# A change to a kernel

A Trainium2 kernel in raw Bass. Each change is traced through the code before it is run; then its result is given, and at the end why.

## The inputs

From the reference program:

~~~python
D_MODEL = 1024
BATCH = 1
SEQ = 256
DEPTH = 2
DEC_BATCH = 1
DEC_SEQ = 256
PAST_LEN = 128
N_EVEN = (DEPTH + 1) // 2
N_ODD = DEPTH // 2
ALPHA = (2.0 * DEPTH) ** 0.25
BETA = (8.0 * DEPTH) ** -0.25
LN_EPS = 1e-5
D_FF = 2816
CONV_W = 4
CONV_PAD_LEFT = 2
ML_WIDTH = D_MODEL
ML_HEADS = 4
ML_DH = ML_WIDTH // ML_HEADS
ML_QKV_BLOCK = 4
ML_NBLK = ML_WIDTH // ML_QKV_BLOCK
ML_CHUNK = 128
LRU_WIDTH = D_MODEL
LRU_BLOCKS = 16
LRU_BDIM = LRU_WIDTH // LRU_BLOCKS
LRU_C = 8.0
HG_HEADS = 8
HG_DH = 128
HG_WIDTH = HG_HEADS * HG_DH
HG_CHUNK = 16
RET_HEADS = 4
RET_DK = 256
RET_DV = 256
RET_QK_WIDTH = RET_HEADS * RET_DK
RET_WIDTH = RET_HEADS * RET_DV
RET_CHUNK = 128
ROPE_BASE = 10000.0
EVEN_SIZES = [ML_WIDTH, ML_WIDTH, LRU_WIDTH, LRU_WIDTH]
ODD_SIZES = [HG_WIDTH] * 5 + [RET_QK_WIDTH, RET_QK_WIDTH, RET_WIDTH, RET_WIDTH]
EVEN_IN = sum(EVEN_SIZES)
ODD_IN = sum(ODD_SIZES)
kernel_name = 'hybrid_bidir_mlstm_rglru_hgrn2_retnet_encoder'
~~~

The reference program's inputs, by name, type and shape:

~~~text
x_prompt: float32 [1, 256, 1024]
x_sample: float32 [1, 256, 1024]
ffn_a_w_in: float32 [2, 1024, 5632]
ffn_a_w_out: float32 [2, 2816, 1024]
ffn_b_w_in: float32 [2, 1024, 5632]
ffn_b_w_out: float32 [2, 2816, 1024]
ln_g: float32 [2, 3, 1024]
ln_b: float32 [2, 3, 1024]
ev_w_in: float32 [1, 1024, 4096]
ev_w_out: float32 [1, 2048, 1024]
ml_conv_w: float32 [1, 4, 1024]
ml_conv_b: float32 [1, 1024]
ml_wq: float32 [1, 256, 4, 4]
ml_wk: float32 [1, 256, 4, 4]
ml_wv: float32 [1, 256, 4, 4]
ml_w_ig: float32 [1, 2, 3072, 4]
ml_b_ig: float32 [1, 2, 4]
ml_w_fg: float32 [1, 2, 3072, 4]
ml_b_fg: float32 [1, 2, 4]
ml_norm_g: float32 [1, 1024]
lru_conv_w: float32 [1, 4, 1024]
lru_conv_b: float32 [1, 1024]
lru_w_a: float32 [1, 2, 16, 64, 64]
lru_b_a: float32 [1, 2, 1024]
lru_w_x: float32 [1, 2, 16, 64, 64]
lru_b_x: float32 [1, 2, 1024]
lru_lambda: float32 [1, 2, 1024]
od_w_in: float32 [1, 1024, 9216]
od_w_out: float32 [1, 2048, 1024]
hg_lb_logits: float32 [2, 1024]
hg_norm_g: float32 [1, 1024]
ret_norm_g: float32 [1, 1024]
~~~

## The kernel

This version passes the check below. Parts that the changes do not touch are left out, as marked.

~~~python
from contextlib import ExitStack
import concourse.bass as bass
import numpy as np
from concourse import mybir
F32 = mybir.dt.float32
F32R = mybir.dt.float32r
U8 = mybir.dt.uint8
ALU = mybir.AluOpType
ACT = mybir.ActivationFunctionType
P = 128
SEQS, L = 2, 256
T = SEQS * L
SB = L // P
NB = SEQS * SB
D = 1024
KD = D // P
FF = 2816
FT = FF // P
KH = FT // 2
DEPTH = 2
ALPHA = (2.0 * DEPTH) ** 0.25
EPS = 1e-5
IN_SLOTS, OUT_SLOTS = 2 * FT, 2 * KD
EV_SLOTS, OD_SLOTS = 5 * KD, 10 * KD
NH = 4
HT = 2
HG = 8
LEVELS = 7
BY_ACT = (0, 1, 3, 4, 6, 7)
LOW_DVE = (4, 7)
PAD = 3
VEC = {}
for _name, _n in (("ln_g", 6 * KD), ("ln_b", 6 * KD), ("ml_cw", 4 * KD), ("ml_cb", KD), ("ml_g", KD),
                  ("lru_cw", 4 * KD), ("lru_cb", KD), ("b_a", 2 * KD), ("b_x", 2 * KD), ("lam", 2 * KD),
                  ("lb", 2 * KD), ("hg_g", KD), ("ret_g", KD)):
    VEC[_name] = sum(n for _, n in VEC.values()), _n
NV = sum(n for _, n in VEC.values())
CON = {}
for _name, _n in (("ident", P), ("mean_d", P), ("mean_256", P), ("mean_128", P), ("ones", P),
                  ("tri", 2 * L), ("bd", 32)):
    CON[_name] = sum(n for _, n in CON.values()), _n
NC = sum(n for _, n in CON.values())
NO = 2 * L + NH * 3 * P
def build(nc, a):
    off = [(nc.sbuf_base + 63) // 64 * 64]
    def at(name, shape, dt, where):
        return nc.alloc_sbuf_tensor_at(name, shape, dt, offset=where)
    def size(shape, dt):
        n = 1
        for s in shape[1:]:
            n *= s
        return (n * (1 if dt == U8 else 4) + 31) // 32 * 32
    def sb(name, shape, dt=F32, area=off):
        t = at("sb_" + name, shape, dt, area[0])
        area[0] += size(shape, dt)
        assert area[0] <= nc.sbuf_usable_end, (name, area[0], nc.sbuf_usable_end)
        return t
# ... lines 58 to 61 left out
    xh = sb("xh", [P, KD, T], F32R)
# ... lines 63 to 73 left out
    lb = sb("lb", [P, 3, KD])
    gT = sb("gT", [P, 2, NB, NH])
    odd_area = [off[0]]
    odc = sb("odc", [P, NO], F32, odd_area)
    ev_area = [off[0]]
    negM = sb("negM", [NH, 2, T], F32, ev_area)
    thr = sb("thr", [NH, 2, T], F32, ev_area)
    free = (max(odd_area[0], ev_area[0]) + 511) // 512 * 512
    fa = [free]
    hh = sb("hh", [P, FT, T], F32R, fa)
    hl = sb("hl", [P, FT, T], F32R, fa)
    sg = sb("sg", [P, 2, T], F32, fa)
    hf = sb("hf", [P, 2, T], F32, fa)
    lt = at("sb_lt", [P, 4, T], F32, fa[0] - 4 * T * 4)
    mask_f = at("sb_mask_f", [P, LEVELS, P], F32, fa[0] - LEVELS * P * 4)
    ma = [free]
    yhA = sb("yhA", [P, KD, T], F32R, ma)
    ylA = sb("ylA", [P, KD, T], F32R, ma)
    yB = ma[0]
    yhB = sb("yhB", [P, KD, T], F32R, ma)
    ylB = sb("ylB", [P, KD, T], F32R, ma)
    q_all = at("sb_q_all", [P, KD, T], F32, free)
    k_all = at("sb_k_all", [P, KD, T], F32, free + KD * T * 4)
    tmp = ma[0]
    va = [tmp]
    vT = sb("vT", [P, NB, D], F32, va)
    e0 = [ev_area[0] - 4 * T * 4]
    cc = sb("cc", [P, T], F32, e0)
    cv = sb("cv", [P, SEQS, L], F32, e0)
    vf = sb("vf", [P, T], F32, e0)
    bd = sb("bd", [P, 3, P], F32, e0)
# ... lines 105 to 130 left out
    TA = sb("TA", [P, 3, T], F32, ha)
    TB = sb("TB", [P, 3, T // 2], F32, ha)
    Lo = sb("Lo", [P, 2, T], F32, ha)
    Up = sb("Up", [P, 2, T], F32, ha)
    KQ = sb("KQ", [P, 2, 2, T], F32, ha)
# ... lines 136 to 154 left out
    def cn(name):
        o, n = CON[name]
        return con[:, o:o + n]
    def vc(name, i, n=1):
        return vec[:, bass.ds(VEC[name][0] + i, n)]
    ident, tri = cn("ident"), cn("tri")
    cos, sin = odc[:, 0:L], odc[:, L:2 * L]
    def seqs(ap):
        return ap.rearrange("p (s t) -> p s t", s=SEQS)
    def blocks(ap):
        return ap.rearrange("p (b t) -> p b t", b=NB)
    def halves(ap, B):
        v = ap.rearrange("p r (n two b) -> p r n two b", two=2, b=B)
        return v[:, :, :, 0, :], v[:, :, :, 1, :]
    def spread(ap, B):
        return ap[:, :, :, None].to_broadcast([P, 2, T // (2 * B), B])
    with ExitStack() as ctx:
        ps = ctx.enter_context(nc.psum_tensor("ps", [P, 8, T], F32))
        def sem(name):
            return ctx.enter_context(nc.semaphore("s_" + name))
        const_in, odd_in, out_done = sem("const_in"), sem("odd_in"), sem("out_done")
        x_in = [sem(f"x_in{k}") for k in range(KD)]
        raw_in, bd_in = [sem("raw_in0"), sem("raw_in1")], sem("bd_in")
        hi_done, lo_done, w_used = sem("hi_done"), sem("lo_done"), sem("w_used")
        prep_d, prep_a = sem("prep_d"), sem("prep_a")
        step_done = sem("step_done")
        y_done, mean_mm, sum_done, sq_done = sem("y_done"), sem("mean_mm"), sem("sum_done"), sem("sq_done")
        var_mm, var_in, rstd_done = sem("var_mm"), sem("var_in"), sem("rstd_done")
        msq_done, sub_done = sem("msq_done"), sem("sub_done")
        x_dve, x_act, xh_done, xl_pool, xl_dve = (sem(n) for n in ("x_dve", "x_act", "xh_done", "xl_pool", "xl_dve"))
        scaled = sem("scaled")
        silu_done, glu_done, h_done = sem("silu_done"), sem("glu_done"), sem("h_done")
        um_zero, u_ev, c_lin, c_done, bd_done = sem("um_zero"), sem("u_ev"), sem("c_lin"), sem("c_done"), sem("bd_done")
        q_mm, k_mm, v_mm, q_ev, k_ev, v_ev = (sem(n) for n in ("q_mm", "k_mm", "v_mm", "q_ev", "k_ev", "v_ev"))
        vt_mm, vt_ev, gates_mm, gtok_ev, rows_mm = (sem(n) for n in ("vt_mm", "vt_ev", "gates_mm", "gtok_ev", "rows_mm"))
        rows_a, g_done, marg_done, thr_done, gT_mm, gT_ev = (
            sem(n) for n in ("rows_a", "g_done", "marg_done", "thr_done", "gT_mm", "gT_ev"))
        mb_mm, part_in, qk_mm, t_done, e_done, s_done = (
            sem(n) for n in ("mb_mm", "part_in", "qk_mm", "t_done", "e_done", "s_done"))
        den_mm, abs_done, dmax_done, att_done, z_done = (
            sem(n) for n in ("den_mm", "abs_done", "dmax_done", "att_done", "z_done"))
        pv_mm, hv_done, hmean_mm, hcen_done, hsq_done = (
            sem(n) for n in ("pv_mm", "hv_done", "hmean_mm", "hcen_done", "hsq_done"))
        hvar_mm, hvar_in, hrstd_done = sem("hvar_mm"), sem("hvar_in"), sem("hrstd_done")
# ... lines 199 to 215 left out
        stages = []
# ... lines 217 to 219 left out
        MIX_EVEN, MIX_ODD = NH + KD, HG + NH
        EV_U, EV_M, EV_G = (lambda t: 3 * t), (lambda t: 3 * t + 1), (lambda t: 3 * t + 2)
        EV_Z = {(0, 0): 24, (0, 1): 25, (1, 0): 30, (1, 1): 31, (2, 0): 34, (2, 1): 35, (3, 0): 36, (3, 1): 37}
        ROW_BANKS = (3, 4, 5, 7)
        LRU_BANKS, QKV_BANKS = (5, 3, 4, 7), (1, 0, 5)
        EV_F = (26, 27, 28, 29, 32, 33, 38, 39)
        OD_R = 5 + 7 * HG - 1
        def od_slot(h, j):
            return 5 + 7 * h + j
        def od_next(h, k):
            return od_slot(h, (0, 2, 4, 5, 6)[k])
        def od_ret(r, m):
            return OD_R + 6 * r + m
        class Slot:
            def __init__(self, n0, i, per, j):
                self.half, self.par = n0 // 2 + (per // 2) * i + j // 2, j % 2
                self.n = 2 * self.half + self.par
        block = ctx.enter_context(nc.Block())
        @block.sync
        def _(sync):
            def load(src, kt, sl):
                sync.wait_ge(hi_done, sl.n + 1)
                sync.wait_ge(lo_done, sl.n + 1)
                sync.dma_start(raw[:, sl.par, 0:kt * P], src).then_inc(raw_in[sl.par], 16)
            def stream(w, first, n, kt, n0, begun=False):
                if begun:
                    load(slot_of(w, first + 1), kt, Slot(n0, 0, 2, 1))
                with sync.Fori(int(begun), n // 2) as i:
                    for j in range(2):
                        load(slot_of(w, first + 2 * i + j), kt, Slot(n0, i, 2, j))
            def slot_of(w, n):
                return w[bass.ds(n, 1), :, :].rearrange("a p c -> (a p) c")
            load(slot_of(a["w_in"], 0), KD, Slot(0, 0, 2, 0))
            for k in range(KD):
                sync.dma_start(x[:, k, :], a["x_in"][k, :, :]).then_inc(x_in[k], 16)
            for kind, n0, fi in stages:
                if kind == "ffn":
                    stream(a["w_in"], fi * IN_SLOTS, IN_SLOTS, KD, n0, begun=n0 == 0)
                    stream(a["w_out"], fi * OUT_SLOTS, OUT_SLOTS, KH, n0 + IN_SLOTS)
                elif kind == "even":
                    for t in range(KD):
                        for j in (EV_U(t), EV_M(t), EV_G(t)):
                            load(slot_of(a["w_ev"], j), KD, Slot(n0, 0, 2, j))
                        if t == 0:
                            sync.wait_ge(lzero, 1)
                        else:
                            sync.wait_ge(lg_mm, 4 * t)
                        for b in range(2):
                            sync.dma_start(lbd[64 * b:64 * b + 64, :, 64 * b:64 * b + 64],
                                           a["w_lru"][2 * t + b, :, :, :].rearrange(
                                               "c g d -> c g d")).then_inc(bd_in, 16)
                    stream(a["w_ev"], 3 * KD, 2 * KD, KD, n0 + 3 * KD)
                    stream(a["w_evo"], 0, KD, KD, n0 + EV_SLOTS)
                else:
                    sync.wait_ge(mix_done, MIX_EVEN)
                    sync.dma_start(odc[:], a["odc"]).then_inc(odd_in, 16)
                    stream(a["w_od"], 0, OD_SLOTS, KD, n0)
                    stream(a["w_odo"], 0, KD, KD, n0 + OD_SLOTS)
            for k in range(KD):
                by_act = sum(m <= k for m in BY_ACT)
                if k in BY_ACT:
                    sync.wait_ge(x_act, len(BY_ACT) * (len(stages) - 1) + by_act)
                else:
                    sync.wait_ge(x_dve, (KD - len(BY_ACT)) * (len(stages) - 1) + k + 1 - by_act)
                sync.dma_start(a["out"][k, :, :], x[:, k, :]).then_inc(out_done, 16)
            sync.wait_ge(out_done, 16 * KD)
        @block.gpsimd
        def _(pool):
            pool.sem_inc(lo_done, 2)
            for t, name in ((con, "con"), (vec, "vec"), (mask_f, "pmask"), (w4, "w4"), (wg, "wg"), (gb, "gb"), (sel, "sel")):
                pool.dma_start(t[:], a[name]).then_inc(const_in, 16)
            def lo(kt, sl):
                pool.wait_ge(hi_done, sl.n + 3)
                n = kt * P
                pool.tensor_tensor(wl[:, sl.par, 0:n], raw[:, sl.par, 0:n], wh[:, sl.par, 0:n].bitcast(F32),
                                   ALU.subtract).then_inc(lo_done, 1)
            def los(n, kt, n0, last, begun=False):
                if begun:
                    lo(kt, Slot(n0, 0, 2, 2))
                with pool.Fori(int(begun), n // 2 - 1) as i:
                    for j in range(1, 3):
                        lo(kt, Slot(n0, i, 2, j))
                lo(kt, Slot(n0, n // 2 - 1, 2, 1))
                if last:
                    lo(last, Slot(n0, n // 2 - 1, 2, 2))
            def low_of_x(n):
                for k in range(KD):
                    if k not in LOW_DVE:
                        pool.wait_ge(xh_done, KD * n + k + 1)
                        pool.tensor_tensor(xl[:, k, :], x[:, k, :], xh[:, k, :].bitcast(F32),
                                           ALU.subtract).then_inc(xl_pool, 1)
            lo(KD, Slot(0, 0, 2, 0))
            low_of_x(0)
            lo(KD, Slot(0, 0, 2, 1))
            for st, (kind, n0, fi) in enumerate(stages):
                more = st < len(stages) - 1
                if kind == "ffn":
                    los(IN_SLOTS, KD, n0, KH, begun=True)
                    los(OUT_SLOTS, KH, n0 + IN_SLOTS, KD if more else 0)
                elif kind == "even":
                    los(EV_SLOTS, KD, n0, KD, begun=True)
                    los(KD, KD, n0 + EV_SLOTS, KD if more else 0)
                else:
                    los(OD_SLOTS, KD, n0, KD, begun=True)
                    los(KD, KD, n0 + OD_SLOTS, KD if more else 0)
                if more:
                    lo(KD, Slot(stages[st + 1][1], 0, 2, 1))
                    low_of_x(st + 1)
        @block.tensor
        def _(pe):
            pe.sem_inc(w_used, 2)
            def proj(bank, kt, sl, rh, rl, start=True, stop=True, ks=None):
                first, end = ks or (0, kt)
                if first == 0:
                    pe.wait_ge(hi_done, sl.n + 3)
                    pe.wait_ge(lo_done, sl.n + 3)
                out = ps[:, bank, :]
                for k in range(first, end):
                    w_h, w_l = (w[:, sl.par, k * P:k * P + P] for w in (wh, wl))
                    pe.matmul(out, w_h, rh(k), start=start and k == 0, stop=False)
                    pe.matmul(out, w_l, rh(k), start=False, stop=False)
                    mm = pe.matmul(out, w_h, rl(k), start=False, stop=stop and k == kt - 1)
                if end == kt:
                    mm.then_inc(w_used, 1)
            def of_x(bank, sl, fresh=None, ks=None):
                def x_h(k):
                    if fresh is not None:
                        pe.wait_ge(xh_done, KD * fresh + k + 1)
                    return xh[:, k, :]
                def x_l(k):
                    if fresh is not None:
                        s, n = (xl_dve, LOW_DVE) if k in LOW_DVE else (xl_pool, tuple(set(range(KD)) - set(LOW_DVE)))
                        pe.wait_ge(s, len(n) * fresh + sum(m <= k for m in n))
                    return xl[:, k, :]
                proj(bank, KD, sl, x_h, x_l, ks=ks)
            def ffn_in(fi, n0, st):
                with pe.Fori(0, FT // 2) as i:
                    for b in range(2):
                        pe.wait_ge(glu_done, FT * fi + 2 * i + b + 1)
                        of_x(2 * b, Slot(n0, i, 4, 2 * b), st if b == 0 else None)
                        of_x(2 * b + 1, Slot(n0, i, 4, 2 * b + 1))
            def out_phase(ln, n0, kt, parts, second_half=None):
# ... lines 362 to 385 left out
                pe.matmul(ps[:, 6, :], cn("mean_d"), lt[:, 0, :], start=True, stop=False)
                pe.wait_ge(sq_done, (KD - 1) * ln + KD - 2)
                pe.matmul(ps[:, 7, :], cn("mean_d"), lt[:, 1, :], start=True, stop=False)
                pe.wait_ge(y_done, KD * (ln + 1) + 2)
                pe.matmul(ps[:, 6, :], cn("mean_d"), x[:, KD - 1, :], start=False, stop=True).then_inc(mean_mm, 1)
                pe.wait_ge(sq_done, (KD - 1) * (ln + 1))
                pe.matmul(ps[:, 7, :], cn("mean_d"), lt[:, 2, :], start=False, stop=True).then_inc(var_mm, 1)
            def head_mean(c, bank, src, banked):
                pe.wait_ge(hv_done, c + 1)
                banked()
                for z in range(HT):
                    mm = pe.matmul(ps[:, bank, :], cn("mean_256"), src[:, z, :], start=z == 0, stop=z == HT - 1)
                mm.then_inc(hmean_mm, 1)
            def head_var(c, bank, src):
                pe.wait_ge(hsq_done, c + 1)
                for z in range(HT):
                    mm = pe.matmul(ps[:, bank, :], cn("mean_256"), src(z), start=z == 0, stop=z == HT - 1)
                mm.then_inc(hvar_mm, 1)
            def even(n0, st):
                def sl(j):
                    return Slot(n0, 0, 2, j)
# ... lines 407 to 468 left out
                def keys_queries(h):
                    for q in range(SEQS):
                        for sb_ in range(SB):
                            for z in range(HT):
                                o = q * L + sb_ * P
                                mm = pe.matmul(ps[:, 6 + q, sb_ * L:(sb_ + 1) * L], k_all[:, HT * h + z, o:o + P],
                                               q_all[:, HT * h + z, q * L:(q + 1) * L],
                                               start=z == 0, stop=z == HT - 1)
                    mm.then_inc(qk_mm, 1)
                def early_out(f, bank):
                    def y_b(k):
                        if f == 0 and k in (0, KD - 1):
                            pe.wait_ge(mix_done, KD - (k == 0))
                        return yhB[:, k, :]
                    proj(bank, KD, sl(EV_F[f]), y_b, lambda k: ylB[:, k, :])
# ... lines 484 to 558 left out
                def sl(j):
                    return Slot(n0, 0, 2, j)
                for m in range(5):
                    of_x(m, sl(m), st if m == 0 else None)
                def turn_i(h):
                    pe.wait_ge(a_i, h + 1)
                    for b_ in range(NB):
                        mm = pe.transpose(ps[:, 3, b_ * P:(b_ + 1) * P], hi_[:, b_ * P:(b_ + 1) * P], ident)
                    mm.then_inc(a_vt_mm, 1)
                def variance(h):
                    pe.wait_ge(a_sq, h + 1)
                    pe.matmul(ps[:, 3 if h < HG - 1 else 6, :], cn("mean_128"), hsq[:], start=True,
                              stop=True).then_inc(a_var, 1)
                def mix(h):
                    last = h == HG - 1
                    def nxt(k, *ks):
                        of_x(k, sl(od_next(h, k)), ks=ks or None)
                    def value(*ks):
                        of_x(4, sl(od_slot(h, 1)), ks=ks)
                    def gate(*ks):
                        of_x(3, sl(od_slot(h, 3)), ks=ks)
                    def turn_v():
                        pe.wait_ge(rv_ev, h + 1)
                        for b_ in range(NB):
                            mm = pe.transpose(ps[:, 4, b_ * P:(b_ + 1) * P], rv[:, b_ * P:(b_ + 1) * P], ident)
                        mm.then_inc(rvt_mm, 1)
# ... lines 585 to 666 left out
                def early_out(r, z):
                    proj(z, KD, sl(od_ret(r, 4 + z) if r < NH - 1 else od_ret(r, z)),
                         lambda k: yhA[:, k, :], lambda k: ylA[:, k, :])
                def scores(r, bank):
                    for q in range(SEQS):
                        for sb_ in range(SB):
                            for z in range(HT):
                                o = q * L + sb_ * P
                                mm = pe.matmul(ps[:, bank + q, sb_ * L:(sb_ + 1) * L], rk[:, r % 2, z, o:o + P],
                                               rq[:, r % 2, z, q * L:(q + 1) * L], start=z == 0, stop=z == HT - 1)
                    mm.then_inc(rqk_mm, 1)
                def values(r, bank):
                    pe.wait_ge(ratt_done, r + 1)
                    for z in range(HT):
                        for q in range(SEQS):
                            for sb_ in range(SB):
                                mm = pe.matmul(ps[:, bank + z, q * L:(q + 1) * L], vst[:, HT * r + z, q * SB + sb_, :],
                                               ratt[:, q, sb_, :], start=sb_ == 0, stop=sb_ == SB - 1)
                    mm.then_inc(pv_mm, 1)
                def squares(r):
                    head_var(NH + r, 7, lambda z: rq[:, r % 2, z, :])
# ... lines 688 to 745 left out
                    def y(fresh):
                        def tile(k):
                            if fresh and k in (0, KD - HT):
                                pe.wait_ge(mix_done, mixed - (k == 0))
                            return y_h[:, k, :]
                        return tile
# ... lines 752 to 757 left out
        def _(act):
            def split(kt, sl):
                act.wait_ge(raw_in[sl.par], 16 * (sl.half + 1))
                act.wait_ge(w_used, sl.n + 1)
                act.activation(wh[:, sl.par, 0:kt * P], raw[:, sl.par, 0:kt * P], ACT.Copy).then_inc(hi_done, 1)
            def ln_and_exp():
                act.preload_act_table_set("natural_log_exp_and_others")
            def used(sl):
                act.wait_ge(w_used, sl.n + 3)
            def ffn(fi, n0, nxt):
                def tile(i, b, after, begun=False):
                    if not begun:
                        split(KD, Slot(n0, i, 4, 2 * b + 1))
                    split(after, Slot(n0, i, 4, 2 * b + 2))
                    used(Slot(n0, i, 4, 2 * b))
                    act.wait_ge(glu_done, FT * fi + 2 * i + b + 1)
                    act.activation(sg[:, b, :], ps[:, 2 * b, :], ACT.Silu).then_inc(silu_done, 1)
# ... lines 775 to 780 left out
                tile(FT // 2 - 1, 1, KH)
                out_splits(n0 + IN_SLOTS, KH, nxt)
            def out_splits(n0, kt, nxt, n=OUT_SLOTS):
                with act.Fori(0, n // 2 - 1) as i:
                    split(kt, Slot(n0, i, 2, 1))
                    split(kt, Slot(n0, i, 2, 2))
                split(kt, Slot(n0, n // 2 - 1, 2, 1))
                if nxt:
                    split(KD, Slot(n0, n // 2 - 1, 2, 2))
            def layer_norm(ln):
                ln_and_exp()
                if ln < len(stages) - 1:
                    split(KD, Slot(stages[ln + 1][1], 0, 2, 1))
                act.wait_ge(mean_mm, 2 * ln + 2)
                act.activation(lt[:, 0, :], ps[:, 6, :], ACT.Square).then_inc(msq_done, 1)
                act.wait_ge(var_in, ln + 1)
                act.activation(lt[:, 1, :], lt[:, 3, :], ACT.Ln).then_inc(rstd_done, 1)
                act.wait_ge(rstd_done, 2 * ln + 1)
                act.activation(ps[:, 7, :], lt[:, 1, :], ACT.Exp, scale=-0.5).then_inc(rstd_done, 1)
                for k in range(KD):
                    if k in BY_ACT:
                        act.wait_ge(scaled, KD * ln + k + 1)
                        act.activation(x[:, k, :], x[:, k, :], ACT.Identity,
                                       bias=vc("ln_b", ln * KD + k)).then_inc(x_act, 1)
                    if ln < len(stages) - 1:
                        if k in BY_ACT:
                            act.wait_ge(x_act, len(BY_ACT) * ln + sum(m <= k for m in BY_ACT))
                        else:
                            act.wait_ge(x_dve, (KD - len(BY_ACT)) * ln + sum(m not in BY_ACT for m in range(k + 1)))
                        act.activation(xh[:, k, :], x[:, k, :], ACT.Copy).then_inc(xh_done, 1)
            def head_square(c, src, dst):
                act.wait_ge(hcen_done, c + 1)
                act.activation(dst, src[:], ACT.Square).then_inc(hsq_done, 1)
            def head_rstd(c, r):
                ln_and_exp()
                act.wait_ge(hvar_in, c + 1)
                act.activation(r, r, ACT.Ln).then_inc(hrstd_done, 1)
                act.wait_ge(hrstd_done, 2 * c + 1)
                act.activation(r, r, ACT.Exp, scale=-0.5).then_inc(hrstd_done, 1)
            def even(n0):
                def sl(j):
                    return Slot(n0, 0, 2, j)
                def v_turned(m):
                    act.wait_ge(vt_mm, m + 1)
                    act.activation(vT[:, :, m * P:(m + 1) * P], blocks(ps[:, 7, :]), ACT.Copy).then_inc(vt_ev, 1)
                def decay_root(t):
                    act.wait_ge(lw_done, 2 * t + 2)
                    act.activation(th[:, 0, :, :], th[:, 0, :, :], ACT.Sqrt, scale=0.25).then_inc(lsq_done, 1)
                def gelu(t):
                    used(sl(EV_G(t)))
                    act.activation(lgl[:], ps[:, 2, :], ACT.Gelu_apprx_tanh).then_inc(gelu_done, 1)
                def decay(t):
                    act.wait_ge(lt_done, 4 * t + 2)
                    for d in range(2):
                        act.activation(la[:, d, :], th[:, 0, d, :], ACT.Exp,
                                       scale=sp[:, 1, d * KD + t:d * KD + t + 1],
                                       bias=sp[:, 1, d * KD + t:d * KD + t + 1]).then_inc(la_done, 1)
                    act.wait_ge(la_done, 2 * t + 2)
                    for d in range(2):
                        act.activation(th[:, 0, d, :], th[:, 0, d, :], ACT.Tanh,
                                       scale=sp[:, 2, d * KD + t:d * KD + t + 1],
                                       bias=sp[:, 2, d * KD + t:d * KD + t + 1]).then_inc(lw_done, 1)
                for t in range(KD):
                    used(sl(EV_U(t)))
                    if t == 0:
                        act.wait_ge(lzero, 1)
                    else:
                        act.wait_ge(lx_done, t)
                    act.activation(lum[:, :, 2:2 + L], seqs(ps[:, 1, :]), ACT.Copy).then_inc(lu_ev, 1)
                    if t >= 1:
                        decay_root(t - 1)
# ... lines 852 to 858 left out
                    else:
                        act.wait_ge(v_mm, t)
                        act.wait_ge(c_lin, t)
                    act.activation(um[:, :, 2:2 + L], seqs(ps[:, 0, :]), ACT.Copy).then_inc(u_ev, 1)
                    split(KD, sl(EV_U(t + 1)))
                    act.wait_ge(c_lin, t + 1)
                    if t >= 1:
                        act.wait_ge(k_mm, t)
                    act.activation(seqs(cc[:]), cv[:], ACT.Silu, bias=vc("ml_cb", t)).then_inc(c_done, 1)
                    if t >= 1:
                        act.wait_ge(mix_done, t)
                    for g in range(2):
                        for d in range(2):
                            act.wait_ge(lg_mm, 4 * t + 2 * g + d + 1)
                            act.activation(th[:, g, d, :], ps[:, LRU_BANKS[2 * g + d], :], ACT.Tanh, scale=0.5,
                                           bias=hbias[:, (2 * g + d) * KD + t:(2 * g + d) * KD + t + 1]).then_inc(lt_done, 1)
                    act.wait_ge(q_mm, t + 1)
                    act.activation(q_all[:, t, :], ps[:, QKV_BANKS[0], :], ACT.Copy).then_inc(q_ev, 1)
                    act.wait_ge(k_mm, t + 1)
                    act.activation(k_all[:, t, :], ps[:, QKV_BANKS[1], :], ACT.Copy, scale=1.0 / 16.0).then_inc(k_ev, 1)
                    act.wait_ge(v_mm, t + 1)
                    if t >= 1:
                        act.wait_ge(vt_mm, t)
                    act.activation(vf[:], ps[:, QKV_BANKS[2], :], ACT.Copy).then_inc(v_ev, 1)
                    split(KD, sl(EV_M(t + 1)))
                    decay(t)
                act.wait_ge(gates_mm, 1)
                act.activation(gtok[:].rearrange("p b y h -> p (b y h)"), ps[:, 6, 0:NB * 4 * NH],
                               ACT.Copy).then_inc(gtok_ev, 1)
                v_turned(KD - 1)
                decay_root(KD - 1)
                ln_and_exp()
                act.wait_ge(lix_done, KD)
                for d in range(2):
                    act.wait_ge(rows_mm, 2 * d + 2)
                    act.activation(gi[:, d, :], ps[0:NH, ROW_BANKS[2 * d], :], ACT.Identity,
                                   bias=gb[:, 2 * d:2 * d + 1]).then_inc(rows_a, 1)
                    act.activation(gf[:, d, :], ps[0:NH, ROW_BANKS[2 * d + 1], :], ACT.Identity,
                                   bias=gb[:, 2 * d + 1:2 * d + 2]).then_inc(rows_a, 1)
                act.wait_ge(rows_a, 4)
                act.activation(g1[:], gf[:], ACT.Abs).then_inc(rows_a, 1)
                act.wait_ge(rows_a, 5)
                act.activation(g1[:], g1[:], ACT.Exp, scale=-1.0).then_inc(rows_a, 1)
                act.wait_ge(rows_a, 6)
                act.activation(g2[:], g1[:], ACT.Ln, bias=1.0).then_inc(rows_a, 1)
                split(KD, sl(EV_F[0]))
                gelu(KD - 1)
                act.wait_ge(gT_mm, 1)
                act.activation(gT[:].rearrange("p d b h -> p (d b h)"), ps[:, 4, 0:2 * NB * NH],
                               ACT.Copy).then_inc(gT_ev, 1)
                split(KD, sl(EV_F[1]))
                act.wait_ge(marg_done, 1)
                act.activation(thr[:], g1[:], ACT.Exp).then_inc(thr_done, 1)
                def gate(h, z):
                    used(sl(EV_Z[h, z]))
                    act.activation(zs[:, z, :], ps[:, z, :], ACT.Sigmoid).then_inc(z_done, 1)
# ... lines 915 to 918 left out
                for h in range(NH):
# ... lines 920 to 939 left out
                    act.wait_ge(pv_mm, h + 1)
                    act.activation(hv[:], ps[:, 2:4, :], ACT.Copy).then_inc(hv_done, 1)
                    if h in (1, 2):
                        gate(h, 1)
# ... lines 944 to 947 left out
            def odd(n0):
                def sl(j):
                    return Slot(n0, 0, 2, j)
                def ahead(j):
                    split(KD, sl(j + 2))
                for m in range(2, 7):
                    split(KD, sl(m))
                def value(h):
                    used(sl(3 if h == 0 else od_next(h - 1, 3)))
                    if h >= 1:
                        act.wait_ge(rvt_mm, h)
                    act.activation(hi_[:], ps[:, 3, :], ACT.Copy).then_inc(a_i, 1)
                def front(h):
                    used(sl(0 if h == 0 else od_next(h - 1, 0)))
                    if h >= 1:
                        act.wait_ge(a_diag_mm, h)
                    act.activation(hq[:], ps[:, 0, :], ACT.Sigmoid).then_inc(a_sig, 1)
                    for d in range(2):
                        used(sl(1 + d if h == 0 else od_next(h - 1, 1 + d)))
                        act.activation(TA[:, d, :], ps[:, 1 + d, :], ACT.Sigmoid).then_inc(a_sig, 1)
                    used(sl(4 if h == 0 else od_next(h - 1, 4)))
                    if h >= 1:
                        act.wait_ge(mix_done, MIX_EVEN + h - 1)
                    act.activation(hgs[:, h % 2, :], ps[:, 4, :], ACT.Sigmoid).then_inc(a_sig, 1)
                def root(h):
                    act.wait_ge(a_vin, h + 1)
                    act.activation(hrs[:], hrs[:], ACT.Ln).then_inc(a_rstd, 1)
                    act.wait_ge(a_rstd, 2 * h + 1)
                    act.activation(hrs[:], hrs[:], ACT.Exp, scale=-0.5).then_inc(a_rstd, 1)
                def mix(h):
                    act.wait_ge(a_vt_mm, h + 1)
                    if h >= 1:
                        act.wait_ge(a_pv, h)
                    act.activation(hvt[:], blocks(ps[:, 3, :]), ACT.Copy).then_inc(a_vt, 1)
                    for l in range(LEVELS):
                        if l == 0:
# ... lines 984 to 993 left out
                        elif l == 2:
                            ahead(od_slot(h, 1))
                            act.activation(rv[:], ps[:, 4, :], ACT.Copy).then_inc(rv_ev, 1)
                            if h >= 1:
                                root(h - 1)
                        elif l == 3:
                            ahead(od_slot(h, 2))
                        elif l == 4:
                            ahead(od_slot(h, 3))
                            act.activation(gst[:, h, :], ps[:, 3, :], ACT.Copy).then_inc(rg_ev, 1)
                            act.wait_ge(rvt_mm, h + 1)
                            act.activation(vst[:, h, :, :], blocks(ps[:, 4, :]), ACT.Copy).then_inc(rvt_ev, 1)
                        elif l == 5:
                            if h < HG - 1:
# ... lines 1008 to 1016 left out
                    act.wait_ge(a_off_mm, h + 1)
                    act.activation(hat[:, 1, :, :], blocks(ps[:, 5, :]), ACT.Copy).then_inc(a_off, 1)
                    if h < HG - 1:
                        front(h + 1)
# ... lines 1021 to 1031 left out
                def ret(r):
# ... lines 1033 to 1038 left out
                    act.wait_ge(pv_mm, c + 1)
                    act.activation(rhv[:], ps[:, 6:8, :] if r == 0 else ps[:, 4:6, :], ACT.Copy).then_inc(hv_done, 1)
                    if more:
                        ahead(od_ret(r, 2 if r == 0 else 1))
# ... lines 1043 to 1055 left out
            for k in range(KD):
                act.wait_ge(x_in[k], 16)
                act.activation(xh[:, k, :], x[:, k, :], ACT.Copy).then_inc(xh_done, 1)
            split(KD, Slot(0, 0, 2, 1))
            act.wait_ge(const_in, 16 * 7)
# ... lines 1061 to 1064 left out
            act.wait_ge(prep_a, 2)
            act.activation(sp[:, 1, :], sp[:, 1, :], ACT.Ln, bias=1.0).then_inc(prep_a, 1)
            act.wait_ge(prep_d, 1)
            act.activation(lb[:, 0:2, :], lb[:, 0:2, :], ACT.Exp).then_inc(prep_a, 1)
# ... lines 1069 to 1080 left out
        def _(dve):
            steps = [0]
            def step(ins, n=None):
                steps[0] += 1
                ins.then_inc(step_done, 1)
                dve.wait_ge(step_done, steps[0] + loop[0])
            loop = [0]
            class passes:
                def __init__(self, var, n, per):
                    self.var, self.n, self.per = var, n, per
                def __enter__(self):
                    loop[0], self.at = self.per * self.var, steps[0]
                def __exit__(self, *_):
                    assert steps[0] - self.at == self.per, (steps[0] - self.at, self.per)
                    steps[0] += self.per * (self.n - 1)
                    loop[0] = 0
            def ffn(fi, n0):
                n_ = FT // 2
                with dve.Fori(0, n_) as i, passes(i, n_, 2):
                    for b in range(2):
# ... lines 1101 to 1108 left out
                        dve.tensor_tensor(hl[:, bass.ds(j, 1), :].rearrange("p a t -> p (a t)"), hf[:, b, :],
                                          hh_j.bitcast(F32), ALU.subtract).then_inc(h_done, 1)
            def residual(ln, n0, per):
                S, Q, sq = (lt[:, k, :] for k in range(3))
                c = ps[:, 6, :]
                def done(i, k):
                    return Slot(n0, i, 2 * per, per * (k + 1) - 1).n + 3
# ... lines 1116 to 1127 left out
                step(dve.tensor_tensor(Q, x[:, 1, :], x[:, 1, :], ALU.mult))
                dve.tensor_tensor(Q, Q, sq, ALU.add).then_inc(sq_done, 1)
                def from_c(x_k):
                    if per == 2:
                        return dve.scalar_tensor_tensor(x_k, x_k, ALPHA, c, ALU.mult, ALU.subtract)
                    return dve.tensor_tensor(x_k, x_k, c, ALU.subtract)
                def add(x_k, b, used):
                    dve.wait_ge(w_used, used)
                    dve.tensor_tensor(x_k, x_k, ps[:, 4 + b, :], ALU.add).then_inc(y_done, 1)
                def sums(x_k, k):
                    dve.wait_ge(y_done, KD * ln + k + 3)
                    dve.wait_ge(sum_done, (KD - 2) * ln + k - 1)
                    dve.tensor_tensor(S, S, x_k, ALU.add).then_inc(sum_done, 1)
                    dve.wait_ge(sq_done, (KD - 1) * ln + k - 1)
                    step(dve.tensor_tensor(sq, x_k, x_k, ALU.mult))
                    dve.tensor_tensor(Q, Q, sq, ALU.add).then_inc(sq_done, 1)
                n_ = KD // 2 - 2
                with dve.Fori(0, n_) as i, passes(i, n_, 4):
# ... lines 1146 to 1152 left out
                from_c(x[:, last - 1, :])
                step(from_c(x[:, last, :]))
                add(x[:, last - 1, :], 0, done(n_, 2))
                sums(x[:, last - 1, :], last - 1)
                add(x[:, last, :], 1, done(n_, 3))
                dve.wait_ge(y_done, KD * (ln + 1) + 2)
                dve.wait_ge(sq_done, (KD - 1) * ln + KD - 2)
                dve.tensor_tensor(sq, x[:, last, :], x[:, last, :], ALU.mult).then_inc(sq_done, 1)
            def layer_norm(ln):
                def sub(k):
                    dve.tensor_tensor(x[:, k, :], x[:, k, :], ps[:, 6, :], ALU.subtract).then_inc(sub_done, 1)
                def shift(k):
                    dve.wait_ge(scaled, KD * ln + k + 1)
                    dve.tensor_scalar(x[:, k, :], x[:, k, :], vc("ln_b", ln * KD + k), None,
                                      ALU.add).then_inc(x_dve, 1)
                dve.wait_ge(msq_done, ln + 1)
                sub(0)
                dve.wait_ge(var_mm, ln + 1)
                dve.scalar_tensor_tensor(lt[:, 3, :], ps[:, 7, :], EPS, lt[:, 0, :], ALU.add,
                                         ALU.subtract).then_inc(var_in, 1)
                for k in range(1, 4):
                    sub(k)
                dve.wait_ge(rstd_done, 2 * ln + 2)
                for k in range(KD):
                    dve.wait_ge(sub_done, KD * ln + k + 1)
                    dve.scalar_tensor_tensor(x[:, k, :], x[:, k, :], vc("ln_g", ln * KD + k), ps[:, 7, :],
                                             ALU.mult, ALU.mult).then_inc(scaled, 1)
                    if k + 4 < KD:
                        sub(k + 4)
                    if k not in BY_ACT:
                        shift(k)
                    if k - 2 in LOW_DVE and ln < len(stages) - 1:
                        low_of_x(ln + 1, k - 2)
                if ln < len(stages) - 1:
                    for k in range(KD - 2, KD):
                        if k in LOW_DVE:
                            low_of_x(ln + 1, k)
                dve.wait_ge(scaled, KD * (ln + 1))
            def low_of_x(n, k):
                dve.wait_ge(xh_done, KD * n + k + 1)
                dve.tensor_tensor(xl[:, k, :], x[:, k, :], xh[:, k, :].bitcast(F32), ALU.subtract).then_inc(xl_dve, 1)
            def head_cen(c, bank, v):
                dve.wait_ge(hmean_mm, c + 1)
                dve.tensor_tensor(v[:], v[:], ps[:, bank, None, :].to_broadcast([P, HT, T]),
                                  ALU.subtract).then_inc(hcen_done, 1)
            def head_norm(c, bank, v, r, g, tile, z_, yh, yl):
                dve.wait_ge(hvar_mm, c + 1)
                dve.tensor_scalar(r, ps[:, bank, :], EPS, None, ALU.add).then_inc(hvar_in, 1)
                dve.wait_ge(hrstd_done, 2 * c + 2)
                step(dve.tensor_tensor(v[:], v[:], r[:, None, :].to_broadcast([P, HT, T]), ALU.mult))
                for z in range(HT):
                    ins = dve.scalar_tensor_tensor(v[:, z, :], v[:, z, :], vc(g, tile + z), z_[:, z, :], ALU.mult,
                                                   ALU.mult)
                step(ins)
                y_h = yh[:, bass.ds(tile, HT), :]
                step(dve.tensor_copy(y_h, v[:]))
                dve.tensor_tensor(yl[:, bass.ds(tile, HT), :], v[:], y_h.bitcast(F32),
                                  ALU.subtract).then_inc(mix_done, 1)
            def conv(src, dst, w, b, t):
                for j in range(4):
                    wj = vc(w, KD * j + t)
                    if j:
                        ins = dve.scalar_tensor_tensor(dst[:], src[:, :, j:j + L], wj, dst[:], ALU.mult, ALU.add)
                    elif b:
                        ins = dve.tensor_scalar(dst[:], src[:, :, 0:L], wj, vc(b, t), ALU.mult, ALU.add)
                    else:
                        ins = dve.tensor_scalar(dst[:], src[:, :, 0:L], wj, None, ALU.mult)
                    if j < 3:
                        step(ins)
                return ins
            def even(n0):
# ... lines 1224 to 1227 left out
                def scaled_input(t):
                    dve.wait_ge(lsq_done, t + 1)
                    step(dve.scalar_tensor_tensor(root, la[:], 1.0, root, ALU.add, ALU.mult))
                    step(dve.tensor_tensor(root, root, ix, ALU.mult))
                def scans(t):
                    for q in range(SEQS):
                        c = slice(q * L, (q + 1) * L)
                        dve.tensor_tensor_scan(ix[:, 0, c], la[:, 0, c], root[:, 0, c], 0.0, ALU.mult, ALU.add)
                        ins = dve.tensor_tensor_scan(ix[:, 1, c][:, ::-1], la[:, 1, c][:, ::-1],
                                                     root[:, 1, c][:, ::-1], 0.0, ALU.mult, ALU.add)
                    step(ins)
                def recurrent_out(t):
                    step(dve.tensor_tensor(ix[:, 0, :], ix[:, 0, :], ix[:, 1, :], ALU.add))
                    dve.wait_ge(gelu_done, t + 1)
                    step(dve.tensor_tensor(ix[:, 0, :], ix[:, 0, :], lgl[:], ALU.mult))
                    step(dve.tensor_copy(yhB[:, t, :], ix[:, 0, :]))
                    dve.tensor_tensor(ylB[:, t, :], ix[:, 0, :], yhB[:, t, :].bitcast(F32),
                                      ALU.subtract).then_inc(mix_done, 1)
                for t in range(KD):
                    if t >= 1:
# ... lines 1248 to 1274 left out
                def scan(dst, d0, d1, op0, op1):
                    for q in range(SEQS):
                        for d in range(2):
                            def way(t_):
                                return t_ if d == 0 else t_[:, ::-1]
                            c = slice(q * L, (q + 1) * L)
                            ins = dve.tensor_tensor_scan(way(dst[:, d, c]), d0(d, c, way), way(d1(d, c)), 0.0, op0, op1)
                    return ins
                ones = cn("ones")[0:NH, 0:1].to_broadcast([NH, L])
                step(scan(g2, lambda d, c, way: ones, lambda d, c: gf[:, d, c], ALU.mult, ALU.add))
                dve.tensor_tensor(gi[:], gi[:], g2[:], ALU.subtract).then_inc(g_done, 1)
                dve.wait_ge(g_done, 1)
                step(scan(g1, lambda d, c, way: way(gi[:, d, c]), lambda d, c: gi[:, d, c], ALU.max, ALU.max))
# ... lines 1288 to 1291 left out
                def early_out(f, bank):
                    dve.wait_ge(w_used, Slot(n0, 0, 2, EV_F[f]).n + 3)
                    dve.scalar_tensor_tensor(x[:, f, :], x[:, f, :], ALPHA, ps[:, bank, :], ALU.mult,
                                             ALU.add).then_inc(part_in, 1)
# ... lines 1296 to 1363 left out
                def variance(h):
                    dve.wait_ge(a_var, h + 1)
                    dve.tensor_scalar(hrs[:], ps[:, 3 if h < HG - 1 else 6, :], EPS, None, ALU.add).then_inc(a_vin, 1)
                def out_of(h):
                    dve.wait_ge(a_rstd, 2 * h + 2)
                    step(dve.scalar_tensor_tensor(ho[:], ps[:, 7, :], vc("hg_g", h), hrs[:], ALU.mult, ALU.mult))
                    step(dve.tensor_tensor(ho[:], ho[:], hgs[:, h % 2, :], ALU.mult))
                    step(dve.tensor_copy(yhA[:, h, :], ho[:]))
                    dve.tensor_tensor(ylA[:, h, :], ho[:], yhA[:, h, :].bitcast(F32),
                                      ALU.subtract).then_inc(mix_done, 1)
                def mix(h):
                    def pred(l):
                        dve.wait_ge(a_lv_mm, LEVELS * h + l + 1)
                        dve.copy_predicated(hat[:, 0, :, :], pmask[:, l, None, :].to_broadcast([P, NB, P]),
                                            blocks(ps[:, 6 - l % 2, :])).then_inc(a_pred, 1)
                        dve.wait_ge(a_pred, LEVELS * h + l + 1)
# ... lines 1380 to 1409 left out
                def rope(r, bank, dst, done, j):
                    dve.wait_ge(w_used, Slot(n0, 0, 2, j).n + 3)
                    t1, t2 = seqs(ps[:, bank, :]), seqs(ps[:, bank + 1, :])
                    co, si = (v[:, None, :].to_broadcast([P, SEQS, L]) for v in (cos, sin))
                    for k, (t_, v) in enumerate(((t1, co), (t2, si), (t1, si), (t2, co))):
                        ins = dve.tensor_tensor(seqs(rt[:, k, :]), t_, v, ALU.mult)
                    step(ins)
                    dve.tensor_tensor(dst[:, r % 2, 0, :], rt[:, 0, :], rt[:, 1, :], ALU.subtract)
                    dve.tensor_tensor(dst[:, r % 2, 1, :], rt[:, 2, :], rt[:, 3, :], ALU.add).then_inc(done, 1)
                    dve.wait_ge(done, r + 1)
                def early_out(r, z):
                    dve.wait_ge(w_used, Slot(n0, 0, 2, od_ret(r, 4 + z) if r < NH - 1 else od_ret(r, z)).n + 3)
                    k = 2 * r + z
                    dve.scalar_tensor_tensor(x[:, k, :], x[:, k, :], ALPHA, ps[:, z, :], ALU.mult,
                                             ALU.add).then_inc(part_in, 1)
# ... lines 1425 to 1487 left out
    def put(name, v):
        o, n = CON[name]
        con[:, o:o + n] = v
# ... lines 1491 to 1511 left out
        def both(diff):
            fwd = np.where(diff >= 0, np.exp(np.minimum(diff * lg[h], 0.0)), 0.0)
            bwd = np.where(diff <= 0, np.exp(np.minimum(-diff * lg[NH - 1 - h], 0.0)), 0.0)
            return (fwd + bwd) / np.sqrt(HT * P)
# ... lines 1516 to 1519 left out
    def cols(w):
        return np.asarray(w).reshape(-1, P).T
    def slots(w, kh, tiles):
        k, m = w.shape
        w = w.reshape(kh, k // P // kh, P, m // P, P).transpose(3, 0, 2, 1, 4)[tiles]
        return w.reshape(len(tiles) * kh, P, -1)
# ... lines 1526 to 1535 left out
    def inner(h):
        return [part * KD + h for part in range(5)]
    def turn(part, r):
        return [(5 + part) * KD + HT * r + z for z in range(HT)]
# ... lines 1540 to 1545 left out
    f, at = odo[0::2], 5 + 7 * HG - 1
# ... lines 1547 to 1565 left out
def kernel(**inputs):
    import concourse.bacc as bacc
    from concourse.bass_utils import run_bass_kernel_spmd
    arrays = _layout(inputs)
    nc = bacc.Bacc("TRN2", target_bir_lowering=False, num_devices=1)
    aps = {k: nc.dram_tensor(k, w.shape, mybir.dt.from_np(w.dtype), kind="ExternalInput").ap()
           for k, w in arrays.items()}
    aps["out"] = nc.dram_tensor("out", (KD, P, T), F32, kind="ExternalOutput").ap()
    build(nc, aps)
    r = run_bass_kernel_spmd(nc, [arrays], core_ids=[0])
    y = r.results[0]["out"].reshape(D, SEQS, L).transpose(1, 2, 0)
    return np.ascontiguousarray(y[0:1]), np.ascontiguousarray(y[1:2])
~~~

## The check

Each version is built for the chip and then run in the instruction-level simulator with its race detector on. The run must end, and the outputs must be finite and agree with the reference within bounds. A version can fail by a data race, a semaphore race, a deadlock, NaN or inf, wrong values, a read of memory that it has not written, or a refusal by the build. The simulator fills memory that was never written with NaN and refuses most reads of bytes that still belong to an earlier tile. The race detector takes semaphore waits and drains, with what follows from them, as order. Queue order serves between TensorE's matmuls and transposes, except in the row-tile case below; on another engine it does not order a compute instruction's write after an earlier compute instruction's read, whatever the distance. It also counts as data races, when nothing orders them, two engines on one PSUM bank and 32-partition quadrant, reads included; two matmuls from different row tiles of one tiling mode into one bank and quadrant; and two Pool instructions in which different Q7 cores both read or both write the same 16 partitions, the cores being counted from each operand's start partition. A wait on an engine's compute instruction covers its earlier compute instructions. Most reads of SBUF or PSUM bytes last written under another tensor's name are refused, padding included.

## Change 1, to the kernel above

~~~diff
--- before.py
+++ after.py
@@ -27,6 +27,7 @@
 HG = 8
 LEVELS = 7
 BY_ACT = (0, 1, 3, 4, 6, 7)
+SUB_POOL = (4, 5, 6, 7)
 LOW_DVE = (4, 7)
 PAD = 3
 VEC = {}
@@ -86,6 +87,7 @@
     hf = sb("hf", [P, 2, T], F32, fa)
     lt = at("sb_lt", [P, 4, T], F32, fa[0] - 4 * T * 4)
     mask_f = at("sb_mask_f", [P, LEVELS, P], F32, fa[0] - LEVELS * P * 4)
+    mean_c = at("sb_mean_c", [P, T], F32, free)
     ma = [free]
     yhA = sb("yhA", [P, KD, T], F32R, ma)
     ylA = sb("ylA", [P, KD, T], F32R, ma)
@@ -180,7 +182,7 @@
         step_done = sem("step_done")
         y_done, mean_mm, sum_done, sq_done = sem("y_done"), sem("mean_mm"), sem("sum_done"), sem("sq_done")
         var_mm, var_in, rstd_done = sem("var_mm"), sem("var_in"), sem("rstd_done")
-        msq_done, sub_done = sem("msq_done"), sem("sub_done")
+        msq_done, mean_ev, sub_done, sub_pool = sem("msq_done"), sem("mean_ev"), sem("sub_done"), sem("sub_pool")
         x_dve, x_act, xh_done, xl_pool, xl_dve = (sem(n) for n in ("x_dve", "x_act", "xh_done", "xl_pool", "xl_dve"))
         scaled = sem("scaled")
         silu_done, glu_done, h_done = sem("silu_done"), sem("glu_done"), sem("h_done")
@@ -306,8 +308,15 @@
                 for k in range(KD):
                     if k not in LOW_DVE:
                         pool.wait_ge(xh_done, KD * n + k + 1)
+                        if n and k in BY_ACT:
+                            pool.wait_ge(x_act, len(BY_ACT) * (n - 1) + sum(m <= k for m in BY_ACT))
                         pool.tensor_tensor(xl[:, k, :], x[:, k, :], xh[:, k, :].bitcast(F32),
                                            ALU.subtract).then_inc(xl_pool, 1)
+            def centre(ln):
+                pool.wait_ge(mean_ev, ln + 1)
+                pool.wait_ge(sq_done, (KD - 1) * (ln + 1))
+                for k in SUB_POOL:
+                    pool.tensor_tensor(x[:, k, :], x[:, k, :], mean_c[:], ALU.subtract).then_inc(sub_pool, 1)
             lo(KD, Slot(0, 0, 2, 0))
             low_of_x(0)
             lo(KD, Slot(0, 0, 2, 1))
@@ -324,6 +333,8 @@
                     los(KD, KD, n0 + OD_SLOTS, KD if more else 0)
                 if more:
                     lo(KD, Slot(stages[st + 1][1], 0, 2, 1))
+                centre(st)
+                if more:
                     low_of_x(st + 1)
         @block.tensor
         def _(pe):
@@ -793,6 +804,7 @@
                     split(KD, Slot(stages[ln + 1][1], 0, 2, 1))
                 act.wait_ge(mean_mm, 2 * ln + 2)
                 act.activation(lt[:, 0, :], ps[:, 6, :], ACT.Square).then_inc(msq_done, 1)
+                act.activation(mean_c[:], ps[:, 6, :], ACT.Copy).then_inc(mean_ev, 1)
                 act.wait_ge(var_in, ln + 1)
                 act.activation(lt[:, 1, :], lt[:, 3, :], ACT.Ln).then_inc(rstd_done, 1)
                 act.wait_ge(rstd_done, 2 * ln + 1)
@@ -800,13 +812,14 @@
                 for k in range(KD):
                     if k in BY_ACT:
                         act.wait_ge(scaled, KD * ln + k + 1)
+                        if ln < len(stages) - 1:
+                            act.activation(xh[:, k, :], x[:, k, :], ACT.Identity,
+                                           bias=vc("ln_b", ln * KD + k)).then_inc(xh_done, 1)
+                            act.wait_ge(xh_done, KD * (ln + 1) + k + 1)
                         act.activation(x[:, k, :], x[:, k, :], ACT.Identity,
                                        bias=vc("ln_b", ln * KD + k)).then_inc(x_act, 1)
-                    if ln < len(stages) - 1:
-                        if k in BY_ACT:
-                            act.wait_ge(x_act, len(BY_ACT) * ln + sum(m <= k for m in BY_ACT))
-                        else:
-                            act.wait_ge(x_dve, (KD - len(BY_ACT)) * ln + sum(m not in BY_ACT for m in range(k + 1)))
+                    elif ln < len(stages) - 1:
+                        act.wait_ge(x_dve, (KD - len(BY_ACT)) * ln + sum(m not in BY_ACT for m in range(k + 1)))
                         act.activation(xh[:, k, :], x[:, k, :], ACT.Copy).then_inc(xh_done, 1)
             def head_square(c, src, dst):
                 act.wait_ge(hcen_done, c + 1)
@@ -1165,20 +1178,22 @@
                     dve.wait_ge(scaled, KD * ln + k + 1)
                     dve.tensor_scalar(x[:, k, :], x[:, k, :], vc("ln_b", ln * KD + k), None,
                                       ALU.add).then_inc(x_dve, 1)
+                own_ = KD - len(SUB_POOL)
                 dve.wait_ge(msq_done, ln + 1)
-                sub(0)
                 dve.wait_ge(var_mm, ln + 1)
                 dve.scalar_tensor_tensor(lt[:, 3, :], ps[:, 7, :], EPS, lt[:, 0, :], ALU.add,
                                          ALU.subtract).then_inc(var_in, 1)
-                for k in range(1, 4):
+                dve.wait_ge(mean_ev, ln + 1)
+                for k in range(own_):
                     sub(k)
                 dve.wait_ge(rstd_done, 2 * ln + 2)
                 for k in range(KD):
-                    dve.wait_ge(sub_done, KD * ln + k + 1)
+                    if k < own_:
+                        dve.wait_ge(sub_done, own_ * ln + k + 1)
+                    else:
+                        dve.wait_ge(sub_pool, len(SUB_POOL) * ln + k + 1 - own_)
                     dve.scalar_tensor_tensor(x[:, k, :], x[:, k, :], vc("ln_g", ln * KD + k), ps[:, 7, :],
                                              ALU.mult, ALU.mult).then_inc(scaled, 1)
-                    if k + 4 < KD:
-                        sub(k + 4)
                     if k not in BY_ACT:
                         shift(k)
                     if k - 2 in LOW_DVE and ln < len(stages) - 1:
@@ -1190,6 +1205,8 @@
                 dve.wait_ge(scaled, KD * (ln + 1))
             def low_of_x(n, k):
                 dve.wait_ge(xh_done, KD * n + k + 1)
+                if n and k in BY_ACT:
+                    dve.wait_ge(x_act, len(BY_ACT) * (n - 1) + sum(m <= k for m in BY_ACT))
                 dve.tensor_tensor(xl[:, k, :], x[:, k, :], xh[:, k, :].bitcast(F32), ALU.subtract).then_inc(xl_dve, 1)
             def head_cen(c, bank, v):
                 dve.wait_ge(hmean_mm, c + 1)
~~~

### Trace

1. Hunks in order.
- `SUB_POOL = (4, 5, 6, 7)` is added.
- `mean_c` [P, T] F32, 2048 bytes, is placed at offset `free`, on top of `hh[:, 0]`, `yhA[:, 0]` and `q_all[:, 0]`.
- Semaphores `mean_ev` and `sub_pool` are added.
- Pool `low_of_x` gains an `x_act` wait; a new `centre(ln)` writes x[4..7] and is called before `low_of_x(st + 1)`.
- ACT copies bank 6 to `mean_c`; for `BY_ACT` tiles it writes `xh` from x plus bias first, then x in place.
- DVE drops `sub(0)` before `var_mm` and the trailing `sub(k + 4)`, and waits on `mean_ev`, `sub_done` or `sub_pool`.
- DVE `low_of_x` gains an `x_act` wait.

2. Who else owns the bytes of `mean_c`? `lt` and `mask_f` are placed back from the end of `fa`. `hh` and `hl` are 22*512*4 = 45056 bytes each, so 2048 bytes at `free` reach neither. `odc`, `negM`, `thr` and the `e0` tensors (7680 bytes within 8192) end at or below `free`. Anything in this region that lived across a layer norm would have to survive `hh[:, 0]` in each ffn stage. Part of the tensor list is left out, so the forecast rests on the printed placements.

3. Can the ACT write of `mean_c` meet an older reader? It follows `act.wait_ge(mean_mm, 2 * ln + 2)`. That increment sits on the PE matmul of x[KD-1], after all matmuls of hh or yh, and matmuls complete in program order per the Trainium skill's TensorE page. PE had also waited `y_done, KD * (ln + 1) + 2`, which covers DVE's earlier reads of hh or yhA. Both kinds of reader are closed.

4. Can a next-stage write hit `mean_c` while Pool still reads it? Pool reads in `centre`. DVE waits `sub_pool` up to 4*ln+4 before `scaled` reaches 8*(ln+1), and ACT waits that `scaled` for k=7. Later DVE and ACT writes to `hh`, `q_all` or `yhA` therefore follow Pool's reads. The write itself covers all of [P, T] under the name `mean_c` before any read, so no foreign or unwritten bytes are read.

5. PSUM bank 6: ACT runs Square, then Copy, both reading it. DVE formerly read bank 6 right after `msq_done`; would that now collide with the Copy? After `msq_done` and `var_mm`, DVE's first access is `ps[:, 7, :]` with `lt[:, 0, :]`, a different bank. Its first bank 6 read is after `dve.wait_ge(mean_ev, ln + 1)`. ACT then writes bank 7 only after `var_in` and its own `rstd_done`, so DVE's bank 7 read is over. PE's final writes to bank 6 precede `mean_mm`. No shared bank at once.

6. Pool as writer of x[4..7]. Who touched them last? DVE adds and squares them; the last square of x[7] is the 7th `sq_done` of the stage. `pool.wait_ge(sq_done, (KD - 1) * (ln + 1))` is 7 for ln=0, 21 for ln=2, and 7 per stage to the last. An increment of the last square covers DVE's earlier instructions. PE's read of x[7] is covered by `mean_mm` through `mean_ev`. Pool's own earlier read in `low_of_x(st)` is followed by `xl_pool`, which PE waits on for the fresh projection, then by `mean_mm`, ACT and `mean_ev`. That gives a semaphore path rather than reliance on queue order.

7. Operands on Pool: x and `mean_c` are both SBUF F32 with 128 partitions starting at 0. The Trainium skill's GPSIMD page bars PSUM, which is exactly why bank 6 is copied. Each core stays on its own 16 partitions for all four instructions, so no cross-core overlap arises.

8. Counts on DVE. `sub` runs for k=0..3, four `sub_done` per stage; at ln=0 waits are 1..4, at ln=1 they are 5..8. `sub_pool` at ln=0 is 1..4 for k=4..7, at ln=1 5..8. The removed `sub(0)` position only delays the write; x[0..3] readers on DVE and PE are covered by `var_mm`, since PE had waited the final `sq_done`. `sub` is outside `step`, so `step_done` counts stand.

9. ACT order for k=0, ln=0: `scaled` 1, write xh[0] giving `xh_done` 9, wait 8*1+0+1 = 9, then write x[0], giving `x_act` 1. The in-place write thus waits for the read. k=2 takes the `elif`: `x_dve` 1, then Copy gives `xh_done` 11. k=7 gives `xh_done` 16. Each k adds one in both branches. In the last stage no xh is written and no `xh_done` wait runs. Identity already runs on this engine here, and F32R output was already used by Copy.

10. Inverting the order means `xh_done` no longer implies final x. Who depended on that? Pool `low_of_x`: for n=1, k=3 it waits `x_act` 3; k=6 waits 5; k=2 and 5 remain covered by `xh_done`, as ACT waited `x_dve`. DVE: k=4 waits 6*(n-1)+4, k=7 waits 6*n. DVE's last one covers all six ACT writes, so later `residual` and `early_out` accesses to x are ordered. For n=0 ACT does not write x, so the skipped wait is right. PE reads xh by `xh_done` and xl by `xl_pool`/`xl_dve`. Output DMAs wait `x_act` 6*(stages-1)+count, unchanged.

11. Are xh and xl consistent? xh is the F32R rounding of x plus bias, and x is the same sum in fp32. xl = x - xh restores the rest. The values match the former scheme to rounding.

12. Deadlock: Pool reaches `centre` after `lo` of the next stage's slot 1, whose `hi_done` comes from ACT's `split` placed before its `mean_mm` wait. `mean_ev` needs PE's `mean_mm`, and `sq_done` comes before DVE's layer norm. DVE's `low_of_x(ln + 1, 4)` at k=6 needs ACT k=4, which needs `scaled` 5 and x_dve for k=2, both already issued. Pool's `low_of_x` never feeds back into `centre`. No ring. In the final stage `centre` runs alone and finishes.

13. PSUM reuse in the next stage: PE's first projection waits `xh_done` and `xl_dve` for k=7, which follow ACT's mean Copy and DVE's bank 7 reads. Two semaphores are added; the printed names stay below the 256 on the core, of which some are reserved, though lines 199 to 215 are left out.

14. No fault follows from the printed lines. The riskiest new access is Pool's in-place write of x[7] against DVE's last square, closed by `pool.wait_ge(sq_done, (KD - 1) * (ln + 1))`. Next is the early `xh_done`, closed by the new `x_act` waits. A pass is forecast, with some risk in the unseen placements.

Verdict before the run: it passes the check (chance of passing: 90 in 100).

### Result

The version passed the check. It also gave the right result on a Trainium2 chip.

## Why change 1 passed

A near version failed with a data race:

~~~text
RaceCondition: Single-core race (core 0)
WRITE(sb_x_51) without proper synchronization with prior op READ(sb_x_51) which is DVE instruction #117, but this WRITE is only synchronized with DVE instructions through #116.
Prior Instruction I-10147 : DVE TensorTensor wait:S[s_sq_done]>=6 out=[dt.float32@sb_lt_73_set+1024:[[2048, 128], [1, 512]]] in=[dt.float32@sb_x_51_set+3584:[[4096, 128], [1, 512]], dt.float32@sb_x_51_set+3584:[[4096, 128], [1, 512]]] op=AluOpType.mult  update:S[s_sq_done]++1
[cut]
~~~

From that version to this one:

~~~diff
--- before.py
+++ after.py
@@ -315,4 +315,5 @@
             def centre(ln):
                 pool.wait_ge(mean_ev, ln + 1)
+                pool.wait_ge(sq_done, (KD - 1) * (ln + 1))
                 for k in SUB_POOL:
                     pool.tensor_tensor(x[:, k, :], x[:, k, :], mean_c[:], ALU.subtract).then_inc(sub_pool, 1)
@@ -331,7 +332,8 @@
                     los(OD_SLOTS, KD, n0, KD, begun=True)
                     los(KD, KD, n0 + OD_SLOTS, KD if more else 0)
+                if more:
+                    lo(KD, Slot(stages[st + 1][1], 0, 2, 1))
                 centre(st)
                 if more:
-                    lo(KD, Slot(stages[st + 1][1], 0, 2, 1))
                     low_of_x(st + 1)
         @block.tensor
~~~

The easiest place to break is Pool's new in-place write of `x[:, 7, :]` in `centre`. DVE still squares that tile late in `residual`: `dve.tensor_tensor(sq, x[:, last, :], x[:, last, :], ALU.mult)`.

`mean_ev` does not cover that square. It follows `mean_mm`, whose PE matmul waits only `y_done, KD * (ln + 1) + 2`, and the add of x[7] raises that before the square. The square's completion reaches PE through `sq_done` and then `var_mm`, a chain that `mean_ev` does not include.

`pool.wait_ge(sq_done, (KD - 1) * (ln + 1))` closes it: 7 at ln=0, the square's own increment.

The near version lacks that line. Its message shows a read at `sb_x_51_set+3584`, which is 7*512, with `wait:S[s_sq_done]>=6`: the last square at ln=0. "Only synchronized with DVE instructions through #116" fits the x[7] add just before #117. The message does not name the writer; it is likely Pool's fourth subtract.

The moved `lo` adds no order with the square, since it waits `hi_done`. The deciding rule is the check's: a write needs a semaphore path from another engine's earlier read. The message confirms it.

The trace in hindsight. Step 6 decided it: it named the last square of x[7] and gave 7 and 21 as the waits for ln=0 and ln=2, both recounted correct. Step 14 ranked the same access first.

One false statement, in step 12: "Pool's `low_of_x` never feeds back into `centre`". It does, one stage later: `xl_pool` goes to PE, `mean_mm`, `mean_ev` and the next `centre`, as step 6 itself uses. No ring results.

The counts in steps 8 to 10 hold: `sub_done` and `sub_pool` 5 to 8 at ln=1, `xh_done` 9, 11 and 16, `x_act` waits 3, 5 and 6n.

Steps 2 and 13 rested partly on left-out allocations and semaphores. The pass settles those for the check, and the chip gave the right result.

To carry over. When an in-place update moves to another engine, list every last reader of each tile and follow each to the new writer's waits. Here the mean's semaphore chain covered the add of x[7] but not the square issued after it, so that square needed its own wait.
